# A change to a kernel

A Trainium2 kernel in raw Bass. Each change is traced through the code before it is run; then its result is given, and at the end why.

## The inputs

From the reference program:

~~~python
D_MODEL = 1024
BATCH = 1
SEQ = 256
DEPTH = 2
GRID_W = 64
CTX_LEN = 256
HEAD_DIM = 64
A_Q_HEADS = 8
A_KV_HEADS = 2
B_HEADS = 4
B_KEY_DIM = 128
B_VAL_DIM = 128
HGRN_CHUNK = 32
C_HEADS = 16
NA_ROWS = 8
NA_COLS = 16
D_FF = 2816
CONV_W = 3
ROPE_THETA = 10000.0
Q_BLOCK = 128
EPS = 1e-6
ATTN_SCALE = HEAD_DIM ** -0.5
HGRN_SCALE = B_KEY_DIM ** -0.5
N_EVEN = (DEPTH + 1) // 2
N_ODD = DEPTH // 2
A_Q_W = A_Q_HEADS * HEAD_DIM
A_KV_W = A_KV_HEADS * HEAD_DIM
B_K_W = B_HEADS * B_KEY_DIM
B_V_W = B_HEADS * B_VAL_DIM
EVEN_IN_W = A_Q_W + 2 * A_KV_W + 3 * B_K_W + 2 * B_V_W
EVEN_SPLITS = (A_Q_W, A_Q_W + A_KV_W, A_Q_W + 2 * A_KV_W, A_Q_W + 2 * A_KV_W + B_K_W,
               A_Q_W + 2 * A_KV_W + 2 * B_K_W, A_Q_W + 2 * A_KV_W + 3 * B_K_W,
               A_Q_W + 2 * A_KV_W + 3 * B_K_W + B_V_W)
EVEN_OUT_W = A_Q_W + B_V_W
C_W = C_HEADS * HEAD_DIM
CHUNK = 64
N_BRANCH = 3
POOL_GROUPS = 4
POOL_GW = 128
POOL_W = POOL_GROUPS * POOL_GW
ML_HEADS = 4
ML_DH = 128
def setup_inputs(seed=0):
    out = dict(first_inputs(seed))
    for name, value in second_inputs(seed + 1).items():
        if name != "x":
            out[name + "_2"] = value
    return out
def setup_inputs(seed=0):
    import zlib
    import numpy as np
    out = dict(_drawn_inputs(seed))
    spreads = {}
    factors = {'even_q_norm': 3.875,
     'even_k_norm': 3.469,
     'odd_rpb': 4.942,
     'ml_b_i_2': 64.0,
     'moe_b_router_2': 6.178,
     'ml_norm_g_2': 3.133}
    for name, (base, spread) in spreads.items():
        noise = np.random.default_rng([zlib.crc32(name.encode()), seed]).standard_normal(out[name].shape)
        drawn = base * np.exp(spread * noise) if base else spread * noise
        out[name] = __import__('jax').numpy.asarray(drawn.astype(out[name].dtype))
    for name, factor in factors.items():
        out[name] = (out[name] * factor).astype(out[name].dtype)
    return out
~~~

## The kernel

This version passes the check below. Parts that the changes do not touch are left out, as marked.

~~~python
import numpy as np
import concourse.bass as bass
from concourse import mybir
from contextlib import ExitStack
P = 128
D, T, TC = 1024, 256, 512
KT = D // P
DEPTH = 2
A_HEADS, A_KV, DH = 8, 2, 64
B_HEADS, DK = 4, 128
C_HEADS = 16
GRID_W, NA_ROWS, NA_COLS = 64, 8, 16
D_FF, FT = 2816, 2816 // P
POOL_WINDOWS = (2, 4, 8, 16)
ML_HEADS, FOX_HEADS = 4, 8
N_EXPERTS, D_FE = 8, 3584
ET = D_FE // P
EPS = 1e-6
NEG = -1e30
CAP = 80
NSLOT, SLOT = 4, 2048
DOWN_W, EDOWN_W = FT // 2 * P, ET // 2 * P
LEVELS = (0, 1, 2, 4, 8, 16, 32, 64)
MOD_A = 8
SEVEN = ('proj0', 'wout0', 'up0', 'down0', 'proj1', 'swup')
SEVEN_UNITS = {'proj0': 11, 'wout0': 4, 'up0': 22, 'down0': 12, 'proj1': 4, 'swup': 22}
SEVEN_WIDTH = {'proj0': 512, 'wout0': 512, 'up0': 512, 'down0': 512, 'proj1': 512, 'swup': 256}
# ... lines 28 to 33 stand in the diff
        STAGES += [("mod_a", MOD_A, SLOT)]
        for _j in range(11):
            STAGES += [(f"mod_p{2 * _j}", 1, SLOT), (f"proj0_{_j}", 1, SLOT), (f"mod_p{2 * _j + 1}", 1, SLOT)]
        STAGES += [(f"proj0_{_j}", 1, SLOT) for _j in range(11, 14)] + [("mod_b", 48 - MOD_A - MOD_P, SLOT)]
    else:
        STAGES += [("proj1", 12, SLOT)]
    STAGES += [(f"wout{_l}", 4, SLOT), (f"up{_l}", FT, SLOT)]
    STAGES += [(f"down{_l}", 12, SLOT) if f"down{_l}" in DOWNS else (f"down{_l}", 16, DOWN_W)]
for _l in range(DEPTH):
    STAGES += [(f"tproj{_l}", 16, SLOT), (f"gates{_l}", 12, SLOT), (f"branch{_l}", 8, 12 * P), (f"twout{_l}", 4, SLOT)]
    if _l == 0:
        STAGES += [("swup", FT, SLOT), ("swdown", 12, SLOT) if "swdown" in DOWNS else ("swdown", 16, DOWN_W)]
STAGES += [("moe_up", N_EXPERTS * ET, SLOT), ("moe_down", N_EXPERTS * 16, EDOWN_W)]
def columns(parts):
    at, out = 0, {}
    for name, width in parts:
        out[name] = at
        at += width
    out["_end"] = at
    return out
CONSTS = columns([("ident", P), ("mean_d", P), ("mean_dk", P), ("mean_dh", P), ("ones", P), ("swap", P),
                  ("cos", T), ("sin", T), ("causal_add", 2 * P), ("causal_mul", P), ("nsel", 12),
                  ("rcount", 4 * T), ("ones_row", T), ("iota", CAP), ("eps", 1)])
FIRST = columns([("c", KT * 2), ("sel", 2)])
PARAMS = columns([(f"b_mod{l}", 48) for l in range(DEPTH)]
                 + [(f"n{i}_{l}", KT) for l in range(DEPTH) for i in range(4)]
                 + [("q_norm", 1), ("k_norm", 1), ("out_norm", 1)]
                 + [(f"conv{l}", 2 * FT * 4) for l in range(DEPTH)]
                 + [(f"mix_g{l}", KT) for l in range(DEPTH)] + [(f"ffn_g{l}", KT) for l in range(DEPTH)]
                 + [(f"pool_scale{l}", 4) for l in range(DEPTH)] + [(f"ml_conv{l}", 8 * 4) for l in range(DEPTH)]
                 + [(f"ml_g{l}", 4) for l in range(DEPTH)] + [(f"b_i{l}", 1) for l in range(DEPTH)]
                 + [(f"b_f{l}", 1) for l in range(DEPTH)] + [(f"w_small{l}", KT * 16) for l in range(DEPTH)]
                 + [(f"w_grp{l}", 4 * P) for l in range(DEPTH)] + [("w_router", KT * N_EXPERTS), ("b_router", N_EXPERTS),
                 ("final_g", KT)])
def build(nc, dram, out):
# ... lines 69 to 79 left out
    with ctx:
# ... lines 81 to 83 left out
        def S(name):
            if name not in sems:
                sems[name] = ctx.enter_context(nc.semaphore(name))
            return sems[name]
# ... lines 88 to 194 left out
                    ATT_OUT.append(MIX[:, 4 + hp, T + qt * P:T + (qt + 1) * P])
        att_of = [[u for u in range(len(ATT)) if ATT[u][0] == l] for l in range(4)]
        def pairs_to(l):
            return (att_of[l][-1] + 1) // 2
        def turn_lag(l):
            return 1 if l == 0 else 2
        def score_bank(l, u):
            return B[u % 4 if l == 1 else u % 2]
        def turn_bank(l, u):
            return B[(4 if l == 1 else 2) + u % 2]
        def fox_bias(h, qt):
            return X[:, h, T:TC] if qt else MIX[:, h // 2, T + (h % 2) * P:T + (h % 2 + 1) * P]
        def prob(l, u):
            if u % 4 < 2:
                return PR[:, u % 4, :]
            return MIX[:, 2 + u % 4, :] if l == 0 else Y[:, u % 4 - 2, :]
        def biased(l, u, nk):
            return SC[:, (u % 4) * TC:(u % 4) * TC + nk] if l == 1 else H[:, 4 + u % 4, T:T + nk]
        HALF_OF = {"wout1": 0, "twout0": 4, "twout1": 8}
        def tile_in(name, k):
            if k % 2 == 0:
                return S("half_unit"), HALF_OF[name] + k // 2 + 1
            return unit_done, base[name] + k // 2 + 1
        MROW = MIX[:, 7, :].rearrange("p (s t) -> p s t", s=2)
        def mod_bank(n):
            if MOD_A <= n < MOD_A + MOD_P:
                return B[5][:, 2 * P:4 * P]
            return B[4 + 2 * (n % 2) if n < MOD_A else 4][:, 0:2 * P]
        def mod_u(n):
            if n < MOD_A:
                return base["mod_a"] + n
# ... lines 226 to 233 stand in the diff
            late = 24 - EARLY_G
            return range(EARLY_G + late * i // n, EARLY_G + late * (i + 1) // n) if i < n else ()
        def gates_in_ml(i):
            return (i,) if i < EARLY_G else ()
        def gate_bank(i):
            return B[6 + i % 2 if i < EARLY_G else 4 + i % 2]
        def ml_bank(what, h):
            return B[{"bc": 4, "s": 0, "nd": 2}[what] + h % 2]
        def mix_ml(h):
            return MIX[:, h, 0:T]
        def mix_fox(h):
            return MIX[:, 4 + h, T:TC]
        def mix_pool(g):
            return MIX[:, 4 + g, 0:T]
        HA = [H[:, 4:8, :], H[:, 0:4, :]]
        HC = [Y[:, 0:4, :], Y[:, 4:8, :]]
        GRT = [RT[:, :], SC[:, TC:2 * TC]]
        SCv = SC[:, :].rearrange("p (h t) -> p h t", t=TC)
        HQ = PROJ[:, 6 * TC:10 * TC].rearrange("p (h t) -> p h t", t=TC)
        HZ = [PROJ[:, (14 - 4 * d) * TC:(18 - 4 * d) * TC].rearrange("p (h t) -> p h t", t=TC) for d in range(2)]
        HG = PROJ[:, 18 * TC:22 * TC].rearrange("p (h t) -> p h t", t=TC)
        ORDER = [(2, 3, 0, 1), (3, 2, 1, 0)]
        HST = flat(Y[:, 0:6, :]).rearrange("p (n v) -> p n v", v=P)
        HALF = B_HEADS * TC
        def crossed(buf, at, width, m):
            return bass.AP(buf, at, [[KT * TC, P], [2 * m, width // (2 * m)], [HALF + m, 2], [1, m]])
        def later(ap, d, m):
            return ap.rearrange("p (n s m) -> p n s m", s=2, m=m)[:, :, 1 - d, :]
        def block_decay(h, m, for_queries):
            if for_queries:
                at, step = 10 * TC + 2 * m - 1, HALF - m
# ... lines 265 to 274 left out
        def seven_at(name):
            return sum(SEVEN_UNITS[s] for s in SEVEN[:SEVEN.index(name)])
        def seven_u(name, j):
            return proj0_u(j) if name == "proj0" else base[name] + j + (4 if name == "proj1" else 0)
        def result_at(name):
            return sum(4 if s in DOWNS else SEVEN_UNITS[s] for s in SEVEN[:SEVEN.index(name)])
        def result_u(name, j):
            return seven_u(name, 3 * j + 2 if name in DOWNS else j)
        def x_at(name):
            return sum(12 if s in DOWNS else 4 for s in SEVEN[:SEVEN.index(name)])
# ... lines 285 to 415 left out
        def _(pe):
# ... lines 417 to 439 left out
            def mod_unit(n):
                w = unit(mod_u(n)).rearrange("p (k n) -> p k n", n=2 * P)
                if n >= 2:
                    pe.wait_ge(S("mod_row"), n - 1 if n < MOD_A else n)
# ... lines 444 to 447 left out
            def mod_turn(n):
                pe.wait_ge(S("mod_row"), n + 1)
                for t in range(2):
                    mm = pe.matmul(B[5][:, 4 * n + 2 * t:4 * n + 2 * t + 2], MROW[:, n % 2, t * P:(t + 1) * P],
                                   fst[:, FIRST["sel"]:FIRST["sel"] + 2], start=True, stop=True)
                mm.then_inc(S("mod_t"), 1)
            def mod_step(n):
                if n > MOD_A:
                    mod_turn(n - 1)
                mod_unit(n)
            def fm_unit(u, tile, src, width, it=0, tiles_per_it=0, k_n=KT, ready=None, mod=None, half=False):
                w = unit(u, it).rearrange("p (k n) -> p k n", n=2 * P)
                for t in range(2):
# ... lines 461 to 468 left out
                    if t == 0 and mod is not None:
                        mod_step(mod)
# ... lines 471 to 623 left out
            def attention(l):
# ... lines 625 to 630 left out
                        if l == 1 and u >= n0 + 4:
                            pe.wait_ge(S("att_m"), u - 3)
                        if l >= 2 and u >= n0 + 2:
                            pe.wait_ge(S("att_m"), u - 1)
                    for u in (2 * p, 2 * p + 1):
                        _, _, _, q, k, v = ATT[u]
                        pe.matmul(score_bank(l, u)[:, 0:len(v) * P], q, k, start=True, stop=True).then_inc(S("att_s"), 1)
                def turn(u):
                    pe.wait_ge(S("att_p"), u + 1)
                    if u >= n0 + 2:
                        pe.wait_ge(S("att_ptc"), u - 1)
                    for j in range(len(ATT[u][5])):
                        mm = pe.transpose(turn_bank(l, u)[:, j * P:(j + 1) * P], prob(l, u)[:, j * P:(j + 1) * P], ident)
                    mm.then_inc(S("att_t"), 1)
                def values(p):
                    pe.wait_ge(S("att_ptc"), 2 * p + 2)
                    if p >= n0 // 2 + 2:
                        pe.wait_ge(S("att_oc"), p - 1)
                    n = len(ATT[2 * p][5])
                    for j in range(n):
                        for u in (2 * p, 2 * p + 1):
                            lo = DH * (u % 2)
                            mm = pe.matmul(B[6 + p % 2][lo:lo + DH, 0:P], ATT[u][5][j], PTB[:, u % 2, j * P:(j + 1) * P],
                                           start=j == 0, stop=j == n - 1)
                    mm.then_inc(S("att_o"), 1)
                p0, n, late = n0 // 2, len(us) // 2, turn_lag(l)
                for i in range(n + late + 1):
                    mods = mods_at(i) if l == 0 else ()
                    if i < n:
                        scores(p0 + i)
                    for m in mods[:1]:
                        mod_step(m)
# ... lines 663 to 670 stand in the diff
                            mod_step(m)
                        turn(us[2 * (i - late) + 1])
                    if i > late:
                        values(p0 + i - late - 1)
                    for m in mods[1 if i < late else 2:]:
                        mod_step(m)
            def fox_rows(l):
                pe.wait_ge(S("ml_bm"), l + 1)
                for h in range(FOX_HEADS):
                    if h >= 4:
                        pe.wait_ge(S("fox_dm"), FOX_HEADS * l + h - 3)
                    pe.matmul(B[4 + h % 4][:, 0:T], nsel[0:12, ML_HEADS + h:ML_HEADS + h + 1].to_broadcast([12, P]), BR[:, 0:T],
                              start=True, stop=True).then_inc(S("fox_br"), 1)
            def gqa_step(i):
                if i < 6:
                    pe.wait_ge(S("gqa_sq"), i + 1)
                    if i >= 1:
                        pe.wait_ge(S("gqa_rt"), i)
                    pe.matmul(B[6][:, 0:TC], mean_dh, MIX[:, 4 + i % 2, :], start=True, stop=True).then_inc(S("gqa_ms"), 1)
                if i >= 1:
                    pe.wait_ge(S("gqa_n"), i)
                    if i >= 2:
                        pe.wait_ge(S("gqa_rot"), i - 1)
                    pe.matmul(B[7][:, 0:T], C("swap", P), proj0(i - 1)[:, 0:T], start=True, stop=True)\
                      .then_inc(S("gqa_sw"), 1)
            def hgrn_near(i):
                for h in range(B_HEADS):
                    if i >= 2:
                        pe.wait_ge(S("hg_x"), (i - 2) * B_HEADS + h + 1)
                    elif i == 1:
                        pe.wait_ge(S("hg_a"), 2 * h + 2)
                    if i >= 2 and h == 0:
                        pe.wait_ge(S("hg_cp"), i - 1)
                    for c in range(4):
                        for d in range(2):
                            for b in range(4):
                                at = c * P + 32 * b
                                out = B[i % 2][32 * b:32 * b + 32, (4 * h + c) * 32:(4 * h + c + 1) * 32]
                                if i == 0:
                                    mm = pe.matmul(out, HC[d][:, h, at:at + 32], HQ[:, h, at:at + 32], start=d == 0, stop=d == 1)
                                else:
                                    mm = pe.matmul(later(out, d, LEVELS[i]), HC[d][:, h, at:at + 32],
                                                   later(HA[d][:, h, at:at + 32], d, LEVELS[i]), start=True, stop=True)
                    mm.then_inc(S("hg_mm"), 1)
# ... lines 715 to 720 stand in the diff
                            for b in range(4):
                                d, s, t = b % 2, 32 * b, 32 * (b ^ 1)
                                mm = pe.matmul(B[2 + h][s:s + 32, at + t:at + t + 32], HC[d][:, h, at + s:at + s + 32],
                                               HA[d][:, h, at + t:at + t + 32], start=True, stop=True)
                        else:
                            for d in range(2):
                                s, t = 64 * d, 64 * (1 - d)
                                mm = pe.matmul(B[2 + h][s:s + 64, at + t:at + t + 64], HC[d][:, h, at + s:at + s + 64],
                                               HA[d][:, h, at + t:at + t + 64], start=True, stop=True)
                    mm.then_inc(S("hg_mm"), 1)
            def hgrn_tail():
                for h in range(B_HEADS):
                    pe.wait_ge(S("hg_x"), 6 * B_HEADS + h + 1)
                    if h == 0:
                        pe.wait_ge(S("hg_cp"), 6)
                    for d in range(2):
                        n = 2 * h + d
                        if n >= 4:
                            pe.wait_ge(S("hg_ktc"), n - 3)
                        for i in range(3):
                            c = ORDER[d][i]
                            mm = pe.transpose(hg_tail_bank(n)[:, i * P:(i + 1) * P], HC[d][:, h, c * P:(c + 1) * P], ident)
                        mm.then_inc(S("hg_ktt"), 1)
                def updates(i):
                    for n in range(2 * B_HEADS):
                        h, d = n // 2, n % 2
                        mm = pe.matmul(B[(0, 6, 0)[i] + n // 4][:, (n % 4) * P:(n % 4 + 1) * P], carried(d, h)[:, i, :],
                                       BI[:, ORDER[d][i], h * P:(h + 1) * P], start=True, stop=True)
                        mm.then_inc(S("hg_u"), 1)
                def states(i, h):
                    for d in range(2):
                        c = ORDER[d][i + 1]
# ... lines 753 to 944 left out
                            if k % 4 == 3:
                                mm.then_inc(S("mo_t"), 1)
                        pe.wait_ge(S("mo_selt"), e + 2)
                        for i in range(4):
                            pe.wait_ge(S("mo_tc"), e * 2 + (1 if i < 2 else 2))
                            bank = B[(2, 3, 6, 7)[i]]
                            for k in range(2):
                                mm = pe.matmul(bank[:, k * T:(k + 1) * T], OGT[:, 2 * i + k, :], SELT, start=True, stop=True)
                            mm.then_inc(S("mo_s"), 1)
            pe.wait_ge(S("first_in"), 16)
            pe.wait_ge(S("cs_ready"), 2)
            for m in range(MOD_A):
                mod_unit(m)
                if m > 0:
                    mod_turn(m - 1)
            mod_turn(MOD_A - 1)
            pe.wait_ge(S("consts_in"), 16)
            pe.wait_ge(S("params_in"), 16)
            norm(0, TC, 1)
            t0 = tile_base["proj0"]
            for j in range(11):
                seven_unit("proj0", j, ready="norm0_out" if j == 0 else None, tight=True, between=lambda: mod_step(MOD_A + 2 * j))
                mod_step(MOD_A + 2 * j + 1)
                if 3 <= j < 10:
                    gqa_step(j - 3)
            for j in range(3):
                if j == 0:
                    pe.wait_ge(S("sv_c"), 10)
                tm_unit(proj0_u(11 + j), t0 + 22 + 4 * j, 4, late=j == 0)
            pe.wait_ge(S("gqa_rot"), 6)
            pe.wait_ge(lin_free, t0 + 34 + 4)
            attention(0)
# ... lines 977 to 982 stand in the diff
            hgrn_norm()
            pe.wait_ge(S("hg_mix"), 4)
            for j in range(4):
                seven_unit("wout0", j)
            norm(1, TC, 2)
            norm(2, TC, 0)
            seven("up0", "norm2_out")
            seven_down("down0")
            norm(3, TC, 3)
            norm(4, TC, 0)
            u0, t0 = base["proj1"], tile_base["proj1"]
            for j in range(4):
                fm_unit(u0 + j, t0 + 2 * j, H, T, ready=("norm4_out", 0, 2) if j == 0 else None)
            for j in range(4):
                if j == 1:
                    pe.wait_ge(lin_free, t0 + 8 + 4)
                seven_unit("proj1", j)
            for j in range(4):
                tm_unit(u0 + 8 + j, t0 + 16 + 4 * j, 4, b0=4)
            pe.wait_ge(lin_free, t0 + 32 + 4)
            attention(1)
            pe.wait_ge(S("att_oc"), pairs_to(1))
            wout("wout1", MIX, T)
            norm(5, T, 4)
            norm(6, T, 0)
            pairs("up1", T, ("norm6_out", 0, 1))
            down("down1", T, ("ffn_hid", 2 * FT + 2, 1))
            norm(7, T, 5)
            for l in range(DEPTH):
                norm(8 + 2 * l, T, 7 if l else 0)
                u0, t0 = base[f"tproj{l}"], tile_base[f"tproj{l}"]
                small_gates(l)
# ... lines 1015 to 1038 left out
        def _(act):
# ... lines 1040 to 1131 left out
            def mod_row(n):
                act.wait_ge(unit_done, mod_u(n) + 1)
                if n >= 2:
                    act.wait_ge(S("mod_t"), n - 1)
                act.activation(MROW[:, n % 2, :], mod_bank(n), ACT.Copy).then_inc(S("mod_row"), 1)
# ... lines 1137 to 1142 left out
            def attention(l):
# ... lines 1144 to 1155 left out
                    act.wait_ge(S("att_t"), u + 1)
                    if u >= n0 + 2:
                        act.wait_ge(S("att_o"), u // 2)
                    act.activation(PTB[:, u % 2, 0:nk], turn_bank(l, u)[:, 0:nk], ACT.Copy).then_inc(S("att_ptc"), 1)
                n, late = len(us) // 2, turn_lag(l)
                for i in range(n + late):
                    if i < n:
                        exps(us[2 * i])
                        exps(us[2 * i + 1])
                    if l == 0:
                        for m in mods_at(i)[:1]:
                            mod_row(m)
                    if l >= 2:
                        for g in gates_at(i):
                            gate_tile(l - 2, g)
                    if i >= late:
                        turned(us[2 * (i - late)])
                    if l == 0:
                        for m in mods_at(i)[1:2]:
                            mod_row(m)
                    if i >= late:
                        turned(us[2 * (i - late) + 1])
                    if l == 0:
                        for m in mods_at(i)[2:]:
                            mod_row(m)
            def gqa_step(i):
                if i < 6:
                    act.wait_ge(lin_free, tile_base["proj0"] + i + 1 + 4)
                    act.activation(MIX[:, 4 + i % 2, :], proj0(i), ACT.Square).then_inc(S("gqa_sq"), 1)
                if i >= 1:
                    act.wait_ge(S("gqa_ms"), i)
                    if i >= 3:
# ... lines 1188 to 1193 stand in the diff
                    act.activation(SCv[:, h, :], B[2 + h][:, :], ACT.Copy).then_inc(S("hg_sc"), 1)
                for n in range(2 * B_HEADS):
                    act.wait_ge(S("hg_ktt"), n + 1)
                    act.activation(carried(n % 2, n // 2), hg_tail_bank(n)[:, 0:3 * P].rearrange("p (c t) -> p c t", t=P), ACT.Copy)\
                       .then_inc(S("hg_ktc"), 1)
                for j in range(2):
                    act.wait_ge(S("hg_u"), 4 * j + 4)
                    act.activation(flat(HST[:, 4 * j:4 * j + 4, :]), B[j][:, :], ACT.Copy).then_inc(S("hg_s1"), 1)
            def hgrn_norm():
                for h in range(B_HEADS):
                    act.wait_ge(S("hg_done"), h + 1)
                    act.activation(SCv[:, h, :], B[2 + h][:, :], ACT.Square).then_inc(S("hg_sq"), 1)
                act.wait_ge(S("hg_ms"), 1)
                act.activation(stat[:, :], B[6][:, 0:16], ACT.Sqrt, bias=eps).then_inc(S("hg_rt"), 1)
            def gate_rows(l):
                act.wait_ge(S("sg_mm"), l + 1)
                act.activation(rows[0:4, 0, :], B[5][0:4, 0:T], ACT.Identity, bias=W(f"b_i{l}", 1)[0:4])
                step(act.activation(rows[0:12, 1, :], B[5][0:12, T:TC], ACT.Abs, bias=W(f"b_f{l}", 1)[0:12]))
                step(act.activation(rows[0:12, 1, :], rows[0:12, 1, :], ACT.Exp, scale=-1.0))
                act.activation(rows[0:12, 1, :], rows[0:12, 1, :], ACT.Ln, bias=1.0).then_inc(S("ml_ln"), 1)
                act.wait_ge(S("ml_bm"), l + 1)
                act.activation(rows[0:4, 2, :], rows[0:4, 2, :], ACT.Exp, scale=-1.0).then_inc(S("ml_rows"), 1)
            def mlstm(l):
                def weights(h):
                    act.wait_ge(S("ml_w"), ML_HEADS * l + h + 1)
                    act.activation(MW[:, h, :], MW[:, h, :], ACT.Exp).then_inc(S("ml_e"), 1)
                def square(h):
                    act.wait_ge(S("ml_h"), ML_HEADS * l + h + 1)
                    act.activation(MW[:, h, 0:T], MH[:, h, :], ACT.Square).then_inc(S("ml_sq"), 1)
                def rms(h):
                    act.wait_ge(S("ml_ms"), ML_HEADS * l + h + 1)
                    act.activation(MP[:, h, 0:T], ml_bank("bc", h)[:, 0:T], ACT.Sqrt, bias=eps).then_inc(S("ml_rt"), 1)
# ... lines 1226 to 1261 left out
            for m in range(MOD_A // 2):
                mod_row(m)
            squares(0, X, TC, S("x_in"), 16, 0)
            sqrt_table(fst[:, FIRST["sel"]:FIRST["sel"] + 1])
            for m in range(MOD_A // 2, MOD_A):
                mod_row(m)
# ... lines 1268 to 1271 left out
            for j in range(11):
                seven_head("proj0", j)
                mod_row(MOD_A + 2 * j)
                mod_row(MOD_A + 2 * j + 1)
                seven_done("proj0", j)
                for i in (2 * j, 2 * j + 1):
                    if 10 <= i < 18:
                        step(act.activation(flat(Y[:, :, :])[:, ((i - 14) % 8) * TC:((i - 14) % 8 + 1) * TC], proj0(i), ACT.Sigmoid, scale=-1.0))
                        act.activation(proj0(i), proj0(i), ACT.Sigmoid).then_inc(lin_free, 1)
                    elif i >= 6:
                        act.activation(proj0(i), proj0(i), ACT.Silu).then_inc(lin_free, 1)
                    else:
                        act.sem_inc(lin_free, 1)
                if 2 <= j < 9:
                    gqa_step(j - 2)
            for j in range(3):
                for t in range(4):
                    if j < 2:
                        copy_out("proj0", 22 + 4 * j + t, 11 + j, BI[:, t, j * T:(j + 1) * T], T, scale=float(DK) ** -0.5)
                    else:
                        copy_out("proj0", 22 + 4 * j + t, 11 + j, AV[:, t, :], P)
            attention(0)
            hgrn()
            hgrn_norm()
            wout_to_y(1, "wout0", TC)
            root(1, TC)
            squares(2, X, TC, S("norm1_out"), 1, 1)
            root(2, TC)
            shift(2, 2, 24, TC, 0)
            conv_ffn(0, TC)
            down_to_y(3, "down0", TC)
# ... lines 1303 to 1309 stand in the diff
            for j in range(4):
                seven_head("proj1", j)
                seven_done("proj1", j)
                act.sem_inc(lin_free, 2)
            for j in range(4):
                for t in range(4):
                    copy_out("proj1", 16 + 4 * j + t, 8 + j, V1[:, t, j * T:(j + 1) * T], T, b0=4)
            attention(1)
            wout_to_y(5, "wout1", T)
            root(5, T)
            squares(6, X, T, S("norm5_out"), 1, 1)
            root(6, T)
            shift(6, 2, 24, T, 1)
            conv_ffn(1, T)
            down_to_y(7, "down1", T)
            root(7, T)
            for l in range(DEPTH):
                if l == 0:
                    squares(8, X, T, S("norm7_out"), 1, 1)
                else:
                    sqrt_table(eps)
                    squares(10, X, T, lin_free, tile_base["swdown"] + 5, 1)
                root(8 + 2 * l, T)
                gate_rows(l)
                name = f"tproj{l}"
                for i in range(24):
                    if 4 <= i < 12:
                        act.wait_ge(unit_done, base[name] + i // 2 + 1)
                        w = W(f"ml_conv{l}", 32)
                        act.activation(P2[:, i, :], B[(tile_base[name] + i) % 4][:, 0:T], ACT.Copy,
                                       scale=w[:, 4 * (i - 4) + 3:4 * (i - 4) + 4]).then_inc(S("ml_c"), 1)
                        act.wait_ge(S("ml_cv"), 8 * l + i - 3)
# ... lines 1342 to 1401 left out
        def _(dve):
# ... lines 1403 to 1411 left out
                    step(ins)
                else:
                    ins.then_inc(S("norm_acc"), 1)
            def recip_root(n, width):
                dve.wait_ge(S("norm_rt"), n + 1)
                dve.reciprocal(stat[:, 0:width // P], stat[:, 0:width // P]).then_inc(S("norm_r"), 1)
                dve.wait_ge(S("norm_b"), n + 1)
            def modulate(n, width):
                recip_root(n, width)
                for k in range(KT):
                    dve.tensor_tensor(H[:, k, 0:width], X[:, k, 0:width], B[4][:, 0:width], ALU.mult).then_inc(S(f"norm{n}_scaled"), 1)
            def residual(n, width, summed=0):
                for k in range(1 + summed, KT - 1):
                    sum_square(n, k, width)
                recip_root(n, width)
                for k in range(KT + 1):
                    if k < KT:
                        dve.tensor_tensor(Y[:, k, 0:width], Y[:, k, 0:width], B[4][:, 0:width], ALU.mult).then_inc(S(f"norm{n}_scaled"), 1)
                    if k > 0:
                        dve.wait_ge(S(f"norm{n}_scaled"), k)
                        dve.tensor_tensor(X[:, k - 1, 0:width], X[:, k - 1, 0:width], Y[:, k - 1, 0:width], ALU.add)\
                           .then_inc(S(f"norm{n}_out"), 1)
            def plain_norm(n, w, dst, sem):
                recip_root(n, T)
                for k in range(KT):
                    dve.scalar_tensor_tensor(out=dst[:, k, 0:T], in0=X[:, k, 0:T], scalar=w[:, k:k + 1], in1=B[4][:, 0:T],
                                             op0=ALU.mult, op1=ALU.mult).then_inc(sem, 1)
            def mod_vectors(n0, n1):
                dve.wait_ge(S("mod_t"), n1)
                bm = W("b_mod0", 96)[:, 2 * n0:2 * n1]
                dst = MOD[:, :, :, :].rearrange("p l a b -> p (l a) b")[:, 2 * n0:2 * n1, :]
                dve.tensor_tensor(dst, B[5][:, 4 * n0:4 * n1].rearrange("p (a b) -> p a b", b=2),
# ... lines 1444 to 1450 stand in the diff
                    row, pre = FACTORS[i]
                    w = W(f"n{i}_{l}", KT).unsqueeze(2).to_broadcast([P, KT, 2])
                    if pre:
                        ins = dve.scalar_tensor_tensor(out=AB[:, i, :, :], in0=MOD[:, l, row:row + KT, :], scalar=1.0, in1=w,
                                                       op0=ALU.add, op1=ALU.mult)
                    else:
                        ins = dve.tensor_tensor(AB[:, i, :, :], MOD[:, l, row:row + KT, :], w, ALU.mult)
                    step(ins)
            def attention(l):
                us = att_of[l]
                def maxima(u):
                    dve.wait_ge(S("att_s"), u + 1)
                    _, h, qt, _, _, v = ATT[u]
                    nk = len(v) * P
                    s, top = score_bank(l, u)[:, 0:nk], stat[:, u % 4:u % 4 + 1]
                    if l == 0:
                        ins = dve.tensor_reduce(top, s, AX.X, ALU.max, negate=True)
                    else:
                        if l == 1:
                            i = u - us[0]
                            dve.wait_ge(S(f"bias{i % 4}_in"), 16 * (i // 4 + 1))
                        added = bias_slot(u - us[0]) if l == 1 else fox_bias(h, qt)
                        ins = dve.tensor_tensor_reduce(biased(l, u, nk), s, added, -1.0, 3e38, ALU.add, ALU.min, top)
                    ins.then_inc(S("att_m"), 1)
                def normalise(u):
                    nk = len(ATT[u][5]) * P
                    dve.wait_ge(S("att_exp"), u + 1)
                    step(dve.reciprocal(stat[:, 8 + u % 4:9 + u % 4], stat[:, 4 + u % 4:5 + u % 4]))
                    p = prob(l, u)[:, 0:nk]
                    dve.tensor_scalar(p, p, stat[:, 8 + u % 4:9 + u % 4], None, ALU.mult).then_inc(S("att_p"), 1)
                def store(p):
                    dve.wait_ge(S("att_o"), p + 1)
# ... lines 1483 to 1520 left out
                elif 4 <= i < 4 + 2 * B_HEADS:
                    h, d = (i - 4) // 2, i % 2
                    dve.tensor_tensor(HA[d][:, h, :], HQ[:, h, :], HZ[d][:, h, :], ALU.mult).then_inc(S("hg_a"), 1)
            def hgrn():
                def extend(i):
                    m = LEVELS[i]
                    for h in range(B_HEADS):
                        dve.wait_ge(S("hg_mm"), i * B_HEADS + h + 1)
                        q, k = crossed(H, h * TC, TC, m), crossed(Y, h * TC, TC, m)
                        dve.tensor_tensor(q, q, block_decay(h, m, True), ALU.mult)
                        ins = dve.tensor_tensor(k, k, block_decay(h, m, False), ALU.mult)
                        if i == 7:
                            ends = [HZ[0][:, h, n - 1::P] for n in (64, 128)]
                            dve.tensor_tensor(DEC[:, 0, h, :], ends[0], ends[1], ALU.mult)
                            ends = [HZ[1][:, h, n - 1::P] for n in (64, 128)]
                            ins = dve.tensor_tensor(DEC[:, 1, h, :], ends[0], ends[1], ALU.mult)
                        ins.then_inc(S("hg_x"), 1)
                    if i < 7:
                        dve.wait_ge(S("hg_x"), i * B_HEADS)
                        f = PROJ[:, 10 * TC:18 * TC].rearrange("p (n m) -> p n m", m=2 * m)
                        step(dve.tensor_tensor(f[:, :, 2 * m - 1], f[:, :, 2 * m - 1], f[:, :, m - 1], ALU.mult))
                def take(i):
                    dve.wait_ge(S("hg_mm"), i * B_HEADS + B_HEADS)
                    src = B[i % 2][:, :].rearrange("p (c t) -> p c t", t=32)
                    if i == 0:
                        ins = dve.tensor_copy(SCB[:, :, :], src)
                    else:
                        mask = lmask[:, 32 * i:32 * i + 32].unsqueeze(1).to_broadcast([P, 4 * B_HEADS, 32])
                        ins = dve.copy_predicated(SCB[:, :, :], mask, src)
                    ins.then_inc(S("hg_cp"), 1)
                take(0)
                for i in range(1, 8):
# ... lines 1553 to 1558 stand in the diff
                    for n in range(2 * B_HEADS):
                        h, d = n // 2, n % 2
                        c = ORDER[d][i]
                        if i == 2:
                            dve.wait_ge(S("hg_s"), n + 1)
                        dve.wait_ge(S("hg_u"), 8 * i + 4 * (n // 4) + 4)
                        dve.scalar_tensor_tensor(out=HST[:, 8 * i + n, :], in0=HST[:, 8 * (i - 1) + n, :], scalar=DEC[:, d, h, c:c + 1],
                                                 in1=B[(0, 6, 0)[i] + n // 4][:, (n % 4) * P:(n % 4 + 1) * P], op0=ALU.mult, op1=ALU.add)\
                           .then_inc(S("hg_s"), 1)
            def hgrn_norm():
                for h in range(B_HEADS):
                    dve.wait_ge(S("hg_sq"), h + 1)
                    ins = dve.scalar_tensor_tensor(out=MIX[:, 4 + h, :], in0=B[2 + h][:, :], scalar=W("out_norm", 1),
                                                   in1=HG[:, h, :], op0=ALU.mult, op1=ALU.mult)
                step(ins)
                dve.wait_ge(S("hg_rt"), 1)
                dve.reciprocal(stat[:, :], stat[:, :]).then_inc(S("hg_r"), 1)
                for h in range(B_HEADS):
                    dve.wait_ge(S("hg_rb"), h + 1)
                    dve.tensor_tensor(MIX[:, 4 + h, :], MIX[:, 4 + h, :], hg_tail_bank(h)[:, :], ALU.mult).then_inc(S("hg_mix"), 1)
            def x_sums(name, ready=None):
                done, x, per = S("sv_x"), x_at(name), SEVEN_WIDTH[name] // T
                x11, x12, x21, x22 = (x_quarter(name, b, s) for b in range(2) for s in range(2))
                t1, t2, t3, t4 = (x_sum(name, i) for i in range(4))
                if ready:
                    dve.wait_ge(S(ready), 4 * per)
                dve.tensor_tensor(t1, x12, x11, ALU.subtract).then_inc(done, 1)
                if ready:
                    dve.wait_ge(S(ready), KT * per)
                dve.wait_ge(done, x + 1)
                dve.tensor_tensor(t2, x22, t1, ALU.subtract).then_inc(done, 1)
                dve.tensor_tensor(t3, x22, x12, ALU.subtract).then_inc(done, 1)
# ... lines 1591 to 1802 left out
                    r = rt[:, j, :]
                    dve.wait_ge(S("rt_e"), j + 1)
                    step(dve.tensor_scalar(r[:, 22:23], r[:, 19:20], 1.0, None, ALU.add))
                    step(dve.reciprocal(r[:, 20:21], r[:, 22:23]))
                    step(dve.tensor_tensor(r[:, 21:22], r[:, 20:21], r[:, 19:20], ALU.mult))
                    for i in range(2):
                        step(dve.tensor_scalar(r[:, 32 + 8 * i:40 + 8 * i], C("iota", 8), r[:, 16 + i:17 + i], r[:, 20 + i:21 + i],
                                               ALU.is_equal, ALU.mult))
                        step(dve.tensor_scalar(rsel[:, j, i, :], C("iota", 8), r[:, 16 + i:17 + i], None, ALU.is_equal))
                    step(dve.tensor_tensor(r[:, 24:32], rsel[:, j, 0, :], rsel[:, j, 1, :], ALU.add))
                    dve.tensor_tensor(r[:, 48:56], r[:, 32:40], r[:, 40:48], ALU.add).then_inc(S("rt_w"), 1)
            def weight_rows():
                dve.wait_ge(S("rt_t"), 1)
                step(dve.tensor_copy(wrow[:, :], B[4][0:N_EXPERTS, 0:T]))
                dve.tensor_tensor(WD.rearrange("p (e t) -> p e t", t=T), wrow[:, :].unsqueeze(1).to_broadcast([N_EXPERTS, N_EXPERTS, T]),
                                  ident[0:N_EXPERTS, 0:N_EXPERTS].unsqueeze(2).to_broadcast([N_EXPERTS, N_EXPERTS, T]),
                                  ALU.mult).then_inc(S("rt_wr"), 1)
            dve.memset(B[5][:, 4 * 48:TC], 0.0)
            dve.memset(cs[:, :, :], 0.0).then_inc(S("cs_ready"), 1)
            dve.wait_ge(S("masks_in"), 16)
            step(dve.tensor_copy(lmask[:, :], SC[:, 0:6 * 32]))
            for k in range(1, KT - 1):
                sum_square(0, k, TC)
            dve.wait_ge(S("consts_in"), 16)
            dve.wait_ge(S("params_in"), 16)
            mod_vectors(0, MOD_A)
            mod_factors(0, 0, 1)
            modulate(0, TC)
            x_sums("proj0", "norm0_out")
            gqa_weight()
            for j in range(11):
                c_sums("proj0", j)
# ... lines 1835 to 1841 stand in the diff
            x_sums("wout0")
            for j in range(4):
                c_sums("wout0", j)
                for k in ((), (1,), (2, 3), (4, 5))[j]:
                    sum_square(1, k, TC)
            residual(1, TC, 5)
            modulate(2, TC)
            x_sums("up0", "norm2_out")
            conv_ffn(0, TC)
            down_sums("down0", (2,))
            for j in range(4):
                c_sums("down0", j)
                for k in ((), (1,), (2, 3), (4, 5))[j]:
                    sum_square(3, k, TC)
            residual(3, TC, 5)
            mod_factors(1, 0, 4)
            modulate(4, TC)
            x_sums("proj1", "norm4_out")
            for j in range(4):
                c_sums("proj1", j)
            attention(1)
            residual(5, T)
            modulate(6, T)
            conv_ffn(1, T)
            residual(7, T)
            for l in range(DEPTH):
                plain_norm(8 + 2 * l, W(f"mix_g{l}", KT), H, S(f"norm{8 + 2 * l}_out"))
                gate_rows(l)
                causal_conv(l)
                fox_biases(l)
                mlstm(l)
                attention(2 + l)
# ... lines 1874 to 2053 left out
def layout(x):
# ... lines 2055 to 2084 left out
    out["mod_a"], out["mod_b"] = mods[0:MOD_A], mods[MOD_A:]
# ... lines 2086 to 2160 left out
~~~

## The check

Each version is built for the chip and then run in the instruction-level simulator with its race detector on. The run must end, and the outputs must be finite and agree with the reference within bounds. A version can fail by a data race, a semaphore race, a deadlock, NaN or inf, wrong values, a read of memory that it has not written, or a refusal by the build. The simulator fills memory that was never written with NaN and refuses most reads of bytes that still belong to an earlier tile. The race detector takes semaphore waits and drains, with what follows from them, as order. Queue order serves between TensorE's matmuls and transposes, except in the row-tile case below; on another engine it does not order a compute instruction's write after an earlier compute instruction's read, whatever the distance. It also counts as data races, when nothing orders them, two engines on one PSUM bank and 32-partition quadrant, reads included; two matmuls from different row tiles of one tiling mode into one bank and quadrant; and two Pool instructions in which different Q7 cores both read or both write the same 16 partitions, the cores being counted from each operand's start partition. A wait on an engine's compute instruction covers its earlier compute instructions. Most reads of SBUF or PSUM bytes last written under another tensor's name are refused, padding included.

## Change 1, to the kernel above

~~~diff
--- before.py
+++ after.py
@@ -28,6 +28,7 @@
 CHUNKS = ((0, 4), (4, 4), (8, 3))
 DOWNS = ('down0',)
 MOD_P = 22
+MOD_H = (0, 4, 4, 4, 4, 0)
 STAGES = []
 for _l in range(DEPTH):
     if _l == 0:
@@ -226,8 +227,11 @@
             return base[f"mod_p{n - MOD_A}"] if n < MOD_A + MOD_P else base["mod_b"] + n - MOD_A - MOD_P
         def mods_at(i):
             m = MOD_A + MOD_P
-            n = 48 - m
+            n = 48 - m - sum(MOD_H)
             return range(m + n * i // 16, m + n * (i + 1) // 16) if i < 16 else ()
+        def mods_near(i):
+            m = 48 - sum(MOD_H)
+            return range(m + sum(MOD_H[:i]), m + sum(MOD_H[:i + 1]))
         EARLY_G = 8
         def gates_at(i):
             n = FOX_HEADS
@@ -663,8 +667,6 @@
                     if l >= 2:
                         for g in gates_at(i):
                             gate_tile(l - 2, g)
-                    if l == 0 and i == n:
-                        mod_turn(47)
                     if late <= i < n + late:
                         turn(us[2 * (i - late)])
                         for m in mods[1:2]:
@@ -715,6 +717,8 @@
             def hgrn_far(i):
                 for h in range(B_HEADS):
                     pe.wait_ge(S("hg_x"), (i - 2) * B_HEADS + h + 1)
+                    if i == 6 and h == 3:
+                        pe.wait_ge(S("mod_ready"), 3)
                     for c in range(4):
                         at = c * P
                         if i == 6:
@@ -977,6 +981,9 @@
             pe.wait_ge(S("att_oc"), pairs_to(0))
             for i in range(6):
                 hgrn_near(i)
+                for m in mods_near(i):
+                    mod_step(m)
+            mod_turn(47)
             hgrn_far(6)
             hgrn_far(7)
             hgrn_tail()
@@ -1188,6 +1195,9 @@
                         act.wait_ge(S("gqa_n"), i - 2)
                     act.activation(GRT[(i - 1) % 2], B[6][:, 0:TC], ACT.Sqrt, bias=eps).then_inc(S("gqa_rt"), 1)
             def hgrn():
+                for i in range(6):
+                    for m in mods_near(i):
+                        mod_row(m)
                 act.activation(qw[:, :], eps, ACT.Sqrt)
                 for h in range(B_HEADS):
                     act.wait_ge(S("hg_mm"), 7 * B_HEADS + h + 1)
@@ -1303,7 +1313,7 @@
             root(3, TC)
             squares(4, X, TC, S("norm3_out"), 1, 1)
             root(4, TC)
-            act.wait_ge(S("mod_ready"), 2)
+            act.wait_ge(S("mod_ready"), 3)
             shift(4, 0, 0, TC, 1)
             for i in range(4 * 2):
                 copy_out("proj1", i, i // 2, Q1[:, i, :], T, scale=float(DH) ** -0.5)
@@ -1444,7 +1454,7 @@
                                   bm.unsqueeze(2).to_broadcast([P, 2 * (n1 - n0), 2]), ALU.add).then_inc(S("mod_ready"), 1)
             FACTORS = ((8, True), (16, False), (32, True), (40, False))
             def mod_factors(l, i0, i1):
-                dve.wait_ge(S("mod_ready"), 1 if i1 == 1 else 2)
+                dve.wait_ge(S("mod_ready"), 1 if i1 == 1 else 2 + l)
                 if l > 0:
                     dve.wait_ge(S("norm3_out"), KT)
                 for i in range(i0, i1):
@@ -1553,6 +1563,8 @@
                     extend(i)
                     if i < 6:
                         take(i)
+                    if i == 5:
+                        mod_vectors(47 - sum(MOD_H), 48)
                 for i in range(1, 3):
                     if i == 1:
                         dve.wait_ge(S("hg_s1"), 2)
@@ -1835,7 +1847,7 @@
                 if 3 <= j < 10:
                     gqa_prep(j - 3)
             attention(0)
-            mod_vectors(MOD_A, 48)
+            mod_vectors(MOD_A, 47 - sum(MOD_H))
             mod_factors(0, 1, 4)
             hgrn()
             hgrn_norm()
~~~

### Trace

1. The hunks in order.
 - `MOD_H = (0, 4, 4, 4, 4, 0)`, sum 16.
 - `mods_at` now spreads `48 - 30 - 16 = 2` units; new `mods_near(i)` starts at 32.
 - PE attention(0) loses `mod_turn(47)` at `i == n`.
 - `hgrn_far(6)` at `h == 3` waits for `mod_ready` 3.
 - The PE main program runs `mod_step` after each `hgrn_near(i)`, then `mod_turn(47)`. This touches B[4], B[5], MROW and `mod_row`/`mod_t`.
 - ACT `hgrn` begins with `mod_row` for those units.
 - ACT before `shift(4, ...)` waits for `mod_ready` 3.
 - `mod_factors` waits for `2 + l`.
 - DVE `hgrn` runs `mod_vectors(31, 48)` after `take(5)`.
 - The DVE main program runs `mod_vectors(8, 31)` after attention(0).

2. Unit numbering. With n = 2, `mods_at(7)` is range(30+0, 30+1) = {30} and `mods_at(15)` is range(31, 32) = {31}; the other trips are empty. `mods_near` gives {}, 32..35, 36..39, 40..43, 44..47, {}. All of 30..47 appear once, in order, which matches the 18 units of `mod_b`, and all precede wout0. ACT follows the same order.

3. Turns. `mod_step(n)` calls `mod_turn(n - 1)` first. Step 30 turns 29, step 31 turns 30, step 32 turns 31, step 47 turns 46, and the explicit call turns 47. Each `mod_turn` adds one to `mod_t`, so the count reaches 31 after turn 30, during trip 15 of attention(0), and 48 after turn 47. `mod_vectors(8, 31)` waits for `mod_t` 31 and `mod_vectors(31, 48)` waits for 48. Both are reachable.

4. Could the new waits deadlock? `hgrn_far(6)` at h = 3 needs `mod_ready` 3. DVE gives it after `extend(5)` and `take(5)`, which wait for `hg_mm` 24, the end of `hgrn_near(5)`, and for `mod_t` 48, raised just before `hgrn_far(6)`. Neither needs a far matmul. ACT issues all sixteen `mod_row` calls before its wait for `hg_mm` 29. Each needs only a PE unit and an earlier turn, and PE turn n needs `mod_row` n + 1. The cycle does not exist.

5. MROW and B[4]. `mod_row(n)` waits for `mod_t` n - 1, so turn n - 2 has read that MROW half. `mod_unit(n)` waits for `mod_row` n, so B[4] has been read. `hgrn_far` writes B[2 + h], so h = 2 writes B[4] after `mod_turn(47)` waited for `mod_row` 48. `hgrn_norm` writes MIX[:, 7, :] on DVE only after DVE itself waited for `mod_t` 48. The near products use B[0] and B[1] only. What `carried` and SCB overlay is in left-out lines.

6. Factors. The layer 0 rows needed end below 48, and `mod_vectors(8, 31)` fills rows 16..61. `mod_factors(0, 1, 4)` with `mod_ready` 2 is served. For layer 1 it waits for 3. ACT's `shift(4, ...)` uses layer 1 and also waits for 3. The visible consumers are ordered.

7. B[5] at the second reading. `mod_vectors(31, 48)` reads columns 124..191. The last PE write before it is turn 47, covered by `mod_t` 48. The next PE write to B[5] is `hgrn_far(6)` at h = 3, held by `pe.wait_ge(S("mod_ready"), 3)`. That reading is fenced on both sides.

8. B[5] at the first reading. `mod_vectors(8, 31)` reads `B[5][:, 32:124]` after attention(0) on DVE. In the old program every turn was finished by then, since `mod_t` 48 was awaited. Now turns 31..47 come later. Does anything hold turn 31 until that read has ended?
 - PE passes `att_oc` at `pairs_to(0)`, which DVE's attention stores give, before `mod_vectors`.
 - `hgrn_near(0)` has no wait in its printed body: the branches are `i >= 2` and `i == 1`.
 - `hgrn_near(1)` waits for `hg_a` 2, 4, 6, 8. The eight increments come from the DVE code at `4 <= i < 4 + 2 * B_HEADS`. DVE `hgrn()` is printed from `take(0)` onward and raises no `hg_a`, and the main program shows only `mod_vectors` and `mod_factors` between attention(0) and `hgrn()`. So these increments precede the read.
 - `mods_near(1)` then begins with `mod_step(32)`, whose first act is `mod_turn(31)`. Its only wait is `mod_row` 32, from ACT's `mod_row(31)` in trip 15 of attention(0). That ACT instruction depends on PE units and turns, not on `mod_ready`.
 - The matmul writes `B[5][:, 124:128]` on all 128 partitions.

9. Is there a later barrier that would still come before turn 31? The first PE wait behind the DVE read is in `hgrn_near(2)`: `hg_x` 1 and `hg_cp` 1. It stands after `mod_step(32)`..`mod_step(35)`, so turns 31, 32, 33 and 34 all write B[5] with no wait on `mod_ready` 2. No line printed puts one there.

10. Do the disjoint columns (32..123 against 124..139) save it? The Trainium skill's PSUM page says that a TensorE write and a VectorE read in one bank and 32-partition quadrant collide whatever the address, disjoint columns included. The check counts that pair as a data race. `hgrn_near(0)` and `hgrn_near(1)` give 256 small matmuls of distance, which is time but not order.

11. The comparable early spot is fenced. The first `mod_vectors(0, 8)` is followed by `mod_turn(8)` only after `seven_unit("proj0", 0, ready="norm0_out")`, and `norm0_out` depends on `modulate(0)`, which DVE issues after `mod_vectors`. The new split has no such link.

12. Weighing. Counts, rows, the deadlock question and the second B[5] reading all close. What remains is the DVE read of B[5] by `mod_vectors(8, 31)` against PE's `mod_turn(31)` to `mod_turn(34)`, with no semaphore path between them. The forecast is a data race on a PSUM bank. The doubt is whether the detector looks at order or only at overlap in time, since the read would probably end first.

Verdict before the run: it fails with a data race (chance of passing: 12 in 100).

### Result

The version failed with a data race.

~~~text
PsumBankConflict: PSUM bank conflict (core 0): PE WRITE(bank5) and the earlier DVE READ(bank5) both use PSUM bank 5, partitions 0-31, and nothing orders them: the earlier instruction is DVE instruction #231 and engine PE is only synchronized with DVE instructions through #230.
Prior Instruction I-11574 : DVE TensorTensor wait:S[mod_t]>=31 out=[dt.float32@MOD_set+32:[[192, 128], [1, 92]]] in=[dt.float32@bank5_set+32:[[512, 128], [1, 92]], dt.float32@par_set+16:[[1991, 128], [1, 46], [0, 2]]] op=AluOpType.add  update:S[mod_ready]++1
Current Instruction I-2546 :  PE Matmult wait:S[mod_row]>=32 out=[dt.float32@bank5_set+124:[[512, 128], [1, 2]]] in=[dt.float32@fst_set+16:[[18, 128], [1, 2]], dt.float32@MIX_set+3840:[[4096, 128], [1, 128]]] start_tensor_calc=True stop_tensor_calc=True tile_size=(128, 128) tile_position=(0, 0) 
~~~

## Trying a fix

Steps 8 to 10 found this fault. The DVE TensorTensor I-11574, waiting for `mod_t` 31, is `mod_vectors(8, 31)`; the PE Matmult I-2546, waiting for `mod_row` 32 and writing `bank5_set+124`, is `mod_turn(31)`. PE must wait for `mod_ready` 2 before that turn.

~~~diff
--- before.py
+++ after.py
@@ -982,4 +982,6 @@
             for i in range(6):
                 hgrn_near(i)
+                if i == 1:
+                    pe.wait_ge(S("mod_ready"), 2)
                 for m in mods_near(i):
                     mod_step(m)
~~~

The wait stands before `mod_step(32)`, so turns 31 to 47 all follow the DVE read. It cannot deadlock: `mod_ready` 2 needs only `mod_t` 31, raised in attention(0). The third increment comes after `hgrn_near(5)`, hence after this wait. B[4], MROW and the second B[5] reading already have their fences. The remaining risk is a hidden fault in left-out overlays or unit bookkeeping, which looks small. Chance of passing: 88 in 100.

The patched version passed the check.

The run confirms the one added wait on its own; the patched version was not run on a chip. It cures the fault: turn 31 follows the read on bank 5, and all sixteen moved units stay between the `hgrn_near` calls. PE gives up overlapping `mod_step(32)` with that read. "`mod_ready` 2 needs only `mod_t` 31" is too narrow: DVE must also finish attention(0), which needs no later turn. The guard `i == 1` fits `MOD_H` as printed, whose first entry is 0.

## Why change 1 failed

The Trainium skill's PSUM page gives the rule: a TensorE write and a VectorE read in one bank and 32-partition quadrant collide when they overlap in time, even at disjoint columns. The check asks for order there, whatever the distance. In the earlier kernel one `mod_vectors(MOD_A, 48)` waited for `mod_t` 48, so every turn was complete before the read.

On a chip, overlap would raise `PSUM_COLLISION` with wrong reads; whether the two would meet in time is not run.

The trace in hindsight. Step 9 decided it: no wait on `mod_ready` 2 or any later DVE event before turns 31 to 34; steps 8 and 10 supplied the read, the write and the bank rule. The numbers recount: columns 32 to 123 and 124 to 191, `mod_t` 31 and 48, 128 matmuls per `hgrn_near`, hence 256 for two. Step 8 inferred from partly left-out lines where the `hg_a` increments fall; the message agrees that PE's synchronization stops just before the read. The doubt in step 12, order or overlap in time, is settled: the message objects that "nothing orders them". The second reading of bank 5 in step 7 closed, and the patched version keeps its fence.

To carry over. When one read of a PSUM bank is split so that matmuls into other columns of that bank, in the same 32-partition quadrants, now follow the first part, check that TensorE waits for that part's completion, directly or through a later event, before its next write there; disjoint columns and many matmuls in between give no order.
